# Layer-1 input projection start-up: prefetch of the first two residual tiles, weight load in eight transfers, interleaved weight split

A Trainium2 kernel in raw Bass, reviewed for correctness before it was run.

## The reference

~~~python
import jax, jax.numpy as jnp
from jax import lax
import numpy as np
D_MODEL = 1024
BATCH = 1
SEQ = 2048
DEPTH = 2
HEAD_DIM = 64
BLK = 128
ROPE_THETA = 500000.0
ROT_DIM = HEAD_DIM // 4
EPS = 1e-6
SGU_GROUPS = 8
SGU_WIDTH = SGU_GROUPS * HEAD_DIM
SGU_CHUNK = 128
DIL_GROUPS = ((128, 1), (512, 4), (2048, 16))
DIL_HPG = 4
DIL_HEADS = DIL_HPG * len(DIL_GROUPS)
DIL_WIDTH = DIL_HEADS * HEAD_DIM
SWA_Q_HEADS = 16
SWA_KV_HEADS = 2
SWA_WINDOW = 128
N_GROUPS = 4
EXPERTS_PER_GROUP = 8
N_EXPERTS = N_GROUPS * EXPERTS_PER_GROUP
EXPERT_FF = 256
TOP_K = 2
MOE_BLOCK = 128
N_EVEN = (DEPTH + 1) // 2
N_ODD = DEPTH // 2
IN_EVEN = 2 * SGU_WIDTH + 3 * DIL_WIDTH
OUT_EVEN = SGU_WIDTH + DIL_HPG * HEAD_DIM
EVEN_SPLITS = (SGU_WIDTH, 2 * SGU_WIDTH, 2 * SGU_WIDTH + DIL_WIDTH, 2 * SGU_WIDTH + 2 * DIL_WIDTH)
IN_ODD = (SWA_Q_HEADS + 2 * SWA_KV_HEADS) * HEAD_DIM
OUT_ODD = SWA_Q_HEADS * HEAD_DIM
ODD_SPLITS = (SWA_Q_HEADS * HEAD_DIM, (SWA_Q_HEADS + SWA_KV_HEADS) * HEAD_DIM)
kernel_name = "hybrid_sgu_dilated_swa_sink_hmoe"
def rms_norm(x, g):
    xf = x.astype(jnp.float32)
    y = xf * lax.rsqrt(jnp.mean(xf * xf, axis=-1, keepdims=True) + EPS)
    return (y * g.astype(jnp.float32)).astype(x.dtype)
def rope_tables(positions):
    inv = ROPE_THETA ** (-jnp.arange(0, ROT_DIM, 2, dtype=jnp.float32) / ROT_DIM)
    ang = positions.astype(jnp.float32)[..., None] * inv
    return jnp.cos(ang)[:, :, None, :], jnp.sin(ang)[:, :, None, :]
def partial_rope(x, cos, sin):
    xf = x.astype(jnp.float32)
    half = ROT_DIM // 2
    x1, x2, rest = xf[..., :half], xf[..., half:ROT_DIM], xf[..., ROT_DIM:]
    out = jnp.concatenate([x1 * cos - x2 * sin, x2 * cos + x1 * sin, rest], axis=-1)
    return out.astype(x.dtype)
def qk_prep(t, g, cos, sin):
    return partial_rope(rms_norm(t, g), cos, sin)
def banded_attention(q, k, v, max_rel, sinks=None):
    B, L, H, Dh = q.shape
    Hk = k.shape[2]
    rep = H // Hk
    nb = L // BLK
    qb = q.reshape(B, nb, BLK, Hk, rep, Dh)
    kb = k.reshape(B, nb, BLK, Hk, Dh)
    vb = v.reshape(B, nb, BLK, Hk, Dh)
    pad = ((0, 0), (1, 0), (0, 0), (0, 0), (0, 0))
    kk = jnp.concatenate([jnp.pad(kb, pad)[:, :-1], kb], axis=2)
    vv = jnp.concatenate([jnp.pad(vb, pad)[:, :-1], vb], axis=2)
    s = jnp.einsum('bnqgrd,bnkgd->bngrqk', qb, kk,
                   preferred_element_type=jnp.float32) * (Dh ** -0.5)
    i = jnp.arange(BLK)[:, None]
    j = jnp.arange(2 * BLK)[None, :]
    rel = BLK + i - j
    kpos = jnp.arange(nb)[:, None, None] * BLK + j[None] - BLK
    mask = ((rel >= 0) & (rel <= max_rel))[None] & (kpos >= 0)
    s = jnp.where(mask[None, :, None, None], s, -jnp.inf)
    m = jnp.max(s, axis=-1, keepdims=True)
    if sinks is not None:
        sk = sinks.astype(jnp.float32).reshape(1, 1, Hk, rep, 1, 1)
        m = jnp.maximum(m, sk)
    p = jnp.exp(s - m)
    denom = jnp.sum(p, axis=-1, keepdims=True)
    if sinks is not None:
        denom = denom + jnp.exp(sk - m)
    o = jnp.einsum('bngrqk,bnkgd->bnqgrd', (p / denom).astype(v.dtype), vv)
    lse = (m + jnp.log(denom))[..., 0]
    lse = lse.transpose(0, 1, 4, 2, 3).reshape(B, L, H)
    return o.reshape(B, L, H, Dh), lse
def dilated_attention(q, k, v):
    B, S, _, Dh = q.shape
    outs, lses = [], []
    for g, (window, dil) in enumerate(DIL_GROUPS):
        hs = slice(g * DIL_HPG, (g + 1) * DIL_HPG)
        L = S // dil
        Lp = -(-L // BLK) * BLK
        def to_sub(t):
            t = t[:, :, hs].reshape(B, L, dil, DIL_HPG, Dh).transpose(0, 2, 1, 3, 4)
            t = t.reshape(B * dil, L, DIL_HPG, Dh)
            return jnp.pad(t, ((0, 0), (0, Lp - L), (0, 0), (0, 0)))
        o, lse = banded_attention(to_sub(q), to_sub(k), to_sub(v), window // dil)
        o = o[:, :L].reshape(B, dil, L, DIL_HPG, Dh).transpose(0, 2, 1, 3, 4).reshape(B, S, DIL_HPG, Dh)
        lse = lse[:, :L].reshape(B, dil, L, DIL_HPG).transpose(0, 2, 1, 3).reshape(B, S, DIL_HPG)
        outs.append(o)
        lses.append(lse)
    alpha = jax.nn.softmax(jnp.stack(lses), axis=0)
    return jnp.einsum('gbsh,gbshd->bshd', alpha.astype(q.dtype), jnp.stack(outs))
def spatial_gating(u, v, g_norm, w_s, b_s):
    B, S, _ = u.shape
    u = jax.nn.gelu(u)
    v = rms_norm(jax.nn.gelu(v), g_norm)
    vc = v.reshape(B, S // SGU_CHUNK, SGU_CHUNK, SGU_GROUPS, HEAD_DIM)
    w = w_s * jnp.tril(jnp.ones((SGU_CHUNK, SGU_CHUNK), dtype=w_s.dtype))
    s = jnp.einsum('gts,bcsgd->bctgd', w, vc) + b_s.T[:, :, None]
    return u * s.reshape(B, S, SGU_WIDTH)
def even_mixer(h, cos, sin, w_in, w_out, sgu_norm, sgu_w, sgu_b, qn, kn):
    B, S, _ = h.shape
    u, v, q, k, val = jnp.split(h @ w_in, EVEN_SPLITS, axis=-1)
    a = spatial_gating(u, v, sgu_norm, sgu_w, sgu_b)
    q = qk_prep(q.reshape(B, S, DIL_HEADS, HEAD_DIM), qn, cos, sin)
    k = qk_prep(k.reshape(B, S, DIL_HEADS, HEAD_DIM), kn, cos, sin)
    b = dilated_attention(q, k, val.reshape(B, S, DIL_HEADS, HEAD_DIM)).reshape(B, S, -1)
    return jnp.concatenate([a, b], axis=-1) @ w_out
def odd_mixer(h, cos, sin, w_in, w_out, qn, kn, sinks):
    B, S, _ = h.shape
    q, k, v = jnp.split(h @ w_in, ODD_SPLITS, axis=-1)
    q = qk_prep(q.reshape(B, S, SWA_Q_HEADS, HEAD_DIM), qn, cos, sin)
    k = qk_prep(k.reshape(B, S, SWA_KV_HEADS, HEAD_DIM), kn, cos, sin)
    v = v.reshape(B, S, SWA_KV_HEADS, HEAD_DIM)
    o, _ = banded_attention(q, k, v, SWA_WINDOW - 1, sinks)
    return o.reshape(B, S, -1) @ w_out
def hier_moe(h, w_rg, b_rg, w_re, b_re, w_gate, w_up, w_down):
    B, S, D = h.shape
    T = B * S
    x = h.reshape(T, D)
    xf = x.astype(jnp.float32)
    lg = xf @ w_rg.astype(jnp.float32) + b_rg.astype(jnp.float32)
    gi = jnp.argmax(lg, axis=-1)
    p_top = jnp.take_along_axis(jax.nn.softmax(lg, axis=-1), gi[:, None], axis=-1)
    le = jnp.einsum('td,gde->tge', xf, w_re.astype(jnp.float32)) + b_re.astype(jnp.float32)
    idx = jnp.broadcast_to(gi[:, None, None], (T, 1, EXPERTS_PER_GROUP))
    le = jnp.take_along_axis(le, idx, axis=1)[:, 0]
    top_p, top_i = lax.top_k(jax.nn.softmax(le, axis=-1), TOP_K)
    gate = p_top * top_p / jnp.sum(top_p, axis=-1, keepdims=True)
    eid = gi[:, None] * EXPERTS_PER_GROUP + top_i
    P = T * TOP_K
    flat_e = eid.reshape(-1)
    flat_tok = jnp.repeat(jnp.arange(T, dtype=jnp.int32), TOP_K)
    order = jnp.argsort(flat_e)
    se, stok, sw = flat_e[order], flat_tok[order], gate.reshape(-1)[order]
    counts = jnp.bincount(flat_e, length=N_EXPERTS)
    padded = (counts + MOE_BLOCK - 1) // MOE_BLOCK * MOE_BLOCK
    pad_end = jnp.cumsum(padded)
    pad_start = pad_end - padded
    start = jnp.cumsum(counts) - counts
    dest = pad_start[se] + (jnp.arange(P) - start[se])
    R = P + N_EXPERTS * MOE_BLOCK
    nblk = R // MOE_BLOCK
    buf = jnp.zeros((R, D), x.dtype).at[dest].set(x[stok])
    blk_e = jnp.clip(jnp.searchsorted(pad_end, jnp.arange(nblk) * MOE_BLOCK, side='right'),
                     0, N_EXPERTS - 1)
    def run_block(args):
        xb, e = args
        hid = jax.nn.silu(xb @ w_gate[e]) * (xb @ w_up[e])
        return hid @ w_down[e]
    out = lax.map(run_block, (buf.reshape(nblk, MOE_BLOCK, D), blk_e)).reshape(R, D)
    y = jax.ops.segment_sum(out[dest] * sw[:, None].astype(out.dtype), stok, num_segments=T)
    return y.reshape(B, S, D)
def setup_inputs(seed: int = 0) -> dict:
    key = jax.random.key(seed)
    ks = jax.random.split(key, 24)
    f32 = jnp.float32
    def nrm(k, shape, scale):
        return jax.random.normal(k, shape, f32) * scale
    def gain(k, shape):
        return 1.0 + 0.02 * jax.random.normal(k, shape, f32)
    x = jax.random.normal(ks[0], (BATCH, SEQ, D_MODEL), f32)
    positions = jnp.broadcast_to(jnp.arange(SEQ, dtype=jnp.int32), (BATCH, SEQ))
    return {
        "x": x,
        "positions": positions,
        "norm_mix": gain(ks[1], (DEPTH, D_MODEL)),
        "norm_ffn": gain(ks[2], (DEPTH, D_MODEL)),
        "w_in_even": nrm(ks[3], (N_EVEN, D_MODEL, IN_EVEN), D_MODEL ** -0.5),
        "w_out_even": nrm(ks[4], (N_EVEN, OUT_EVEN, D_MODEL), OUT_EVEN ** -0.5),
        "sgu_norm": gain(ks[5], (N_EVEN, SGU_WIDTH)),
        "sgu_w": nrm(ks[6], (N_EVEN, SGU_GROUPS, SGU_CHUNK, SGU_CHUNK), SGU_CHUNK ** -0.5),
        "sgu_b": 1.0 + 0.1 * jax.random.normal(ks[7], (N_EVEN, SGU_GROUPS, SGU_CHUNK), f32),
        "qn_dil": gain(ks[8], (N_EVEN, HEAD_DIM)),
        "kn_dil": gain(ks[9], (N_EVEN, HEAD_DIM)),
        "w_in_odd": nrm(ks[10], (N_ODD, D_MODEL, IN_ODD), D_MODEL ** -0.5),
        "w_out_odd": nrm(ks[11], (N_ODD, OUT_ODD, D_MODEL), OUT_ODD ** -0.5),
        "qn_swa": gain(ks[12], (N_ODD, HEAD_DIM)),
        "kn_swa": gain(ks[13], (N_ODD, HEAD_DIM)),
        "sinks": nrm(ks[14], (N_ODD, SWA_Q_HEADS), 0.5),
        "w_router_g": nrm(ks[15], (DEPTH, D_MODEL, N_GROUPS), D_MODEL ** -0.5),
        "b_router_g": nrm(ks[16], (DEPTH, N_GROUPS), 0.01),
        "w_router_e": nrm(ks[17], (DEPTH, N_GROUPS, D_MODEL, EXPERTS_PER_GROUP), D_MODEL ** -0.5),
        "b_router_e": nrm(ks[18], (DEPTH, N_GROUPS, EXPERTS_PER_GROUP), 0.01),
        "w_gate": nrm(ks[19], (DEPTH, N_EXPERTS, D_MODEL, EXPERT_FF), D_MODEL ** -0.5),
        "w_up": nrm(ks[20], (DEPTH, N_EXPERTS, D_MODEL, EXPERT_FF), D_MODEL ** -0.5),
        "w_down": nrm(ks[21], (DEPTH, N_EXPERTS, EXPERT_FF, D_MODEL), EXPERT_FF ** -0.5),
    }
def reference(x, positions, norm_mix, norm_ffn, w_in_even, w_out_even, sgu_norm, sgu_w, sgu_b,
              qn_dil, kn_dil, w_in_odd, w_out_odd, qn_swa, kn_swa, sinks,
              w_router_g, b_router_g, w_router_e, b_router_e, w_gate, w_up, w_down):
    cos, sin = rope_tables(positions)
    h = x
    for layer in range(DEPTH):
        i = layer // 2
        hn = rms_norm(h, norm_mix[layer])
        if layer % 2 == 0:
            h = h + even_mixer(hn, cos, sin, w_in_even[i], w_out_even[i], sgu_norm[i],
                               sgu_w[i], sgu_b[i], qn_dil[i], kn_dil[i])
        else:
            h = h + odd_mixer(hn, cos, sin, w_in_odd[i], w_out_odd[i], qn_swa[i], kn_swa[i],
                              sinks[i])
        h = h + hier_moe(rms_norm(h, norm_ffn[layer]), w_router_g[layer], b_router_g[layer],
                         w_router_e[layer], b_router_e[layer], w_gate[layer], w_up[layer],
                         w_down[layer])
    return h
_drawn_inputs = setup_inputs
def setup_inputs(seed=0):
    import zlib
    import numpy as np
    out = dict(_drawn_inputs(seed))
    spreads = {}
    factors = {'sgu_norm': 2.764,
     'qn_dil': 5.533,
     'kn_dil': 6.302,
     'qn_swa': 6.319,
     'kn_swa': 8.0,
     'sinks': 200.0,
     'b_router_g': 3.314}
    for name, (base, spread) in spreads.items():
        noise = np.random.default_rng([zlib.crc32(name.encode()), seed]).standard_normal(out[name].shape)
        drawn = base * np.exp(spread * noise) if base else spread * noise
        out[name] = __import__('jax').numpy.asarray(drawn.astype(out[name].dtype))
    for name, factor in factors.items():
        out[name] = (out[name] * factor).astype(out[name].dtype)
    return out
~~~

## The kernel before

This version passed the check below.

Parts that the change does not touch are left out, as marked.

~~~python
import concourse.bass as bass
from concourse import mybir
from contextlib import ExitStack, contextmanager
import numpy as np
F32 = mybir.dt.float32
F32R = mybir.dt.float32r
BF16 = mybir.dt.bfloat16
I32 = mybir.dt.int32
ACT = mybir.ActivationFunctionType
ALU = mybir.AluOpType
AX = mybir.AxisListType.X
P = 128
T = 2048
D = 1024
DK = D // P
NT = T // P
HD = 64
ROT = HD // 4
HALF = ROT // 2
THETA = 500000.0
EPS = 1e-6
SCALE = HD ** -0.5
SGU = 512
SG = 8
DIL = ((1, 16), (4, 4), (16, 1))
NDH = 12
DW = NDH * HD
QUAD = 4 * HD
GROUPS, EPG = 4, 8
NE = GROUPS * EPG
FF = 256
NL = GROUPS + NE
NBMAX = 68
NEG = -1e30
BIG = 1e6
# ... lines 36 to 38 left out
class Step:
# ... lines 40 to 47 left out
    def slot(self, m):
        return self.j % m
    def turn(self, m):
        return self.i * (self.u // m) + self.j // m
def until(eng, count, k):
# ... lines 53 to 73 left out
def looped(eng, total, u, tail, step, chain=None, per=0, head=0):
# ... lines 75 to 87 left out
    for n in range(rounds * u, total):
        step(Step(n // u, n % u, u))
def rows(ap, n):
    v = ap.rearrange("(n p) c -> n p c", p=P)
    if isinstance(n, int):
        return v[n]
    return v[bass.ds(n, 1)].rearrange("a p c -> (a p) c")
class Kernel:
    def __init__(self, nc, ins, out):
        self.nc, self.x, self.out = nc, ins, out
        self.ctx = ExitStack()
    def dram(self, name, shape, dt=F32):
        return self.nc.dram_tensor(name, shape, dt).ap()
    @contextmanager
    def phase(self, name):
        sems = []
        with ExitStack() as s:
            def sb(n, shape, dt=F32):
                return s.enter_context(self.nc.sbuf_tensor(f"{name}_{n}", shape, dt))
            def sem(n):
                sems.append(self.nc.alloc_semaphore(name=f"{name}_{n}"))
                return sems[-1]
            yield sb, sem, s.enter_context(self.nc.Block())
        self.nc.clear_and_free_semaphores(sems)
        self.nc.all_engine_barrier()
    def build(self):
        nc = self.nc
        with self.ctx:
            keep = lambda n, shape, dt=F32: self.ctx.enter_context(nc.sbuf_tensor(n, shape, dt))
            self.ident = keep("ident", [P, P])
            self.masks = keep("masks", [P, 2, 3 * P], BF16)
            self.before = keep("before", [P, P], BF16)
            self.onesb = keep("onesb", [P, P], BF16)
            self.expert_w = keep("expert_w", [P, 2, DK * 2 * FF + 2 * D])
            self.who = keep("who", [P, NBMAX], I32)
            self.where = keep("where", [P, NBMAX], I32)
            self.gates = keep("gates", [P, 1 + NBMAX])
            self.block_e = keep("block_e", [1, NBMAX], I32)
            self.ends_i = keep("ends_i", [1, NE + 2], I32)
            self.ps = self.ctx.enter_context(nc.psum_tensor("ps", [P, 4096], F32))
            self.tick = self.ctx.enter_context(nc.semaphore("tick_pool"))
            self.tick_pe = self.ctx.enter_context(nc.semaphore("tick_pe"))
            self.tick_sp = self.ctx.enter_context(nc.semaphore("tick_sp"))
            self.weights_in = [self.ctx.enter_context(nc.semaphore(f"weights_in{i}")) for i in range(8)]
            self.up_in, self.down_in = ([[self.ctx.enter_context(nc.semaphore(f"{n}{l}{i}")) for i in range(2)] for l in range(2)]
                                        for n in ("up_in", "down_in"))
            self.rope_d = self.dram("rope_d", [T, ROT])
            self.hnT_d = self.dram("hnT_d", [T, 2 * D])
            self.q_d = self.dram("q_d", [T, D])
            self.k_d = self.dram("k_d", [T, DW])
            self.v_d = self.dram("v_d", [T, DW])
            self.a_d = self.dram("a_d", [T, SGU])
            self.o_d = self.dram("o_d", [T, 3 * (QUAD + 8)])
            self.k1_d = self.dram("k1_d", [T, 4 * HD])
            self.v1_d = self.dram("v1_d", [T, 2 * HD])
            self.o1_d = self.dram("o1_d", [T, D])
            self.h_d = [self.dram("h_d", [T, D]), self.out]
            self.y_d = self.dram("y_d", [2 * T, D])
            self.hn_d = [self.dram(f"hn{i}_d", [T, D]) for i in range(2)]
            flat = self.expert_w[:, :, :].rearrange("p s c -> p (s c)")
            slots = flat.rearrange("p (s k n) -> p s k n", s=3, k=DK)
            even = self.x["w_in_even"].rearrange("a (p k) n -> p (a k) n", k=DK)
            self.w_in_qk = flat.rearrange("p (k n) -> p k n", k=DK)
            self.w_in_odd = flat[:, 0:DK * 1280].rearrange("p (k n) -> p k n", k=DK)
            self.pieces = {
                "gate": [(even[:, :, c:c + n], slots[:, i % 3, :, 0:n], at, n, self.weights_in[i])
                         for i, (c, at, n) in enumerate(((0, 0, 512), (512, 512, 512), (2560, 1024, 384), (2944, 1408, 384)))],
                "qk": [(None, self.w_in_qk[:, :, c:c + 512], c, 512, self.weights_in[4]) for c in (0, 512, 1024)],
                "all": [(None, self.w_in_odd[:, :, c:c + n], c, n, self.weights_in[5]) for c, n in ((0, 512), (512, 512), (1024, 256))],
            }
            project_in(self, "gate")
            project_in(self, "qk")
            for layer in range(2):
                with nc.sbuf_tensor(f"out_w{layer}", [P, 8 * D], F32) as self.out_w:
                    NK = (6, DK)[layer]
                    self.w_out = self.out_w[:, 0:NK * D].rearrange("p (k n) -> p k n", k=NK)
                    self.lg = self.out_w[:, 0:NT * NL].rearrange("p (n c) -> p n c", n=NT)
                    if layer == 1:
                        project_in(self, "all")
                    attend(self, layer)
                    project_out(self, layer)
                    route_and_experts(self, layer)
def setup(K, sem, scratch, table):
# ... lines 171 to 204 left out
    def angles(v):
# ... lines 206 to 224 left out
        own_.link(nc.vector.tensor_scalar(rest, rest, 3.1415925, -3.1415925, ALU.min, ALU.max))
        nc.vector.scalar_tensor_tensor(ang, rest, -1.0, rest, ALU.mult, ALU.max).then_inc(tab, 1)
    def sines(a):
        a.wait_ge(tab, 1)
        nc.scalar.activation(table[:, :, 0:HALF], ang, ACT.Sin, scale=-1.0, bias=quarter).then_inc(sin_done, 1)
        nc.scalar.activation(table[:, :, HALF:ROT], rest, ACT.Sin).then_inc(sin_done, 1)
    return load, store, identities, masks, angles, sines, stored
def project_in(K, part):
# ... lines 233 to 238 left out
    G = len(groups)
    NQK = 2 * NDH if even else 18
    NQ = NDH if even else 16
    QKW = NQK * HD
    by_group = [(c0 // HD, min((c0 + wd) // HD, NQK)) for c0, wd in groups]
    VW = DW if even else 2 * HD
    nb = 1 if gating else 2
    stores = 4 if part == "all" else 2
    with K.phase(f"in_{part}") as (sb, sem, block):
# ... lines 248 to 289 left out
        ws_turned, ws_out = sem("ws_turned"), sem("ws_out")
        params = 2 * qk_too + 3 * gating
        gain_in, ident_set = sem("gain_in"), sem("ident_set")
        if gating:
# ... lines 294 to 296 left out
        mix = ps[:, 3072:3072 + SGU]
        def bank(gi):
            return ps[:, 1024 + 512 * gi:1024 + 512 * gi + groups[gi][1]]
        @block.sync
        def _(sp):
            def load(s):
                j, n = s.slot(2), s.n
                if kept:
                    if not isinstance(n, int) or n >= 2:
                        alone(sp, grp, (n - 1) * G, K.tick_sp)
                    sp.dma_start(hnT[:, j, :, :, :].rearrange("p h k c -> p (h k c)").bitcast(F32), rows(K.hnT_d, n)).then_inc(hnT_in[j], 16)
                    return
                if even:
                    alone(sp, turned, n - 1, K.tick_sp)
                    sp.dma_start(xt[:, j, :], rows(K.x["x"].rearrange("a t c -> (a t) c"), n)).then_inc(x_in[j], 16)
                    return
                if not isinstance(n, int) or n >= 2:
                    alone(sp, summed, n - 1, K.tick_sp)
                for r, src in enumerate((K.h_d[0], K.y_d[0:T], K.y_d[T:2 * T])):
                    sp.dma_start(terms[:, j, r, :], rows(src, n)).then_inc(x_in[j], 16)
            def store_sum(s):
                alone(sp, summed, s.n + 1, K.tick_sp)
                sp.dma_start(rows(K.h_d[0], s.n), xt[:, s.slot(2), :]).then_inc(sum_st[s.slot(2)], 16)
            def keep(s):
                alone(sp, x_low, s.n + 1, K.tick_sp)
                sp.dma_start(rows(K.hnT_d, s.n), hnT[:, s.slot(2), :, :, :].rearrange("p h k c -> p (h k c)").bitcast(F32)).then_inc(hnT_st[s.slot(2)], 16)
            def load_cs(s):
                sp.dma_start(cs[:, s.slot(2), :], rows(K.rope_d, s.n)).then_inc(cs_in[s.slot(2)], 16)
            def store(s):
                issue(s)
                sp.wait_ge(st, s.n * (16 * stores) + 16 * stores)
                sp.sem_inc(stored.sem, 1)
            def issue(s):
                b, n = s.slot(nb), s.n
                if gating:
                    alone(sp, act_out, n * G + G, K.tick_sp)
                    sp.dma_start(rows(K.v_d, n), val_[:, b, :]).then_inc(st, 16)
                    alone(sp, gated, n + 1, K.tick_sp)
                    sp.dma_start(rows(K.a_d, n), av[:, :]).then_inc(st, 16)
                    return
                alone(sp, roped, n + 1, K.tick_sp)
                sp.dma_start(rows(K.q_d[:, 0:NQ * HD], n), qk_[:, b, 0:NQ * HD]).then_inc(st, 16)
                if even:
                    sp.dma_start(rows(K.k_d, n), qk_[:, b, DW:2 * DW]).then_inc(st, 16)
                    return
                for dup in range(2):
                    sp.dma_start(rows(K.k1_d, n).rearrange("p (h d c) -> p h d c", h=2, d=2)[:, :, dup, :],
                                 qk_[:, b, D:D + 2 * HD].rearrange("p (h c) -> p h c", h=2)).then_inc(st, 16)
                sp.dma_start(rows(K.v1_d, n), val_[:, b, :]).then_inc(st, 16)
            def step(s):
                if s.plus(2).within(NT):
                    load(s.plus(2))
                if gating:
                    keep(s)
                if not even and s.plus(1).within(NT):
                    store_sum(s.plus(1))
                if gating:
                    store(s)
                elif not isinstance(s.n, int) or s.n >= 1:
                    store(s.plus(-1))
                    if s.plus(1).within(NT):
                        load_cs(s.plus(1))
            def load_piece(n):
                src, place, _, _, there = pieces[n]
                sp.dma_start(place, src).then_inc(there, 16)
            sp.sem_inc(stored.sem, stored.credit)
            sp.wait_ge(ready, 1)
            s0, s1 = Step(0, 0, 2), Step(0, 1, 2)
            load(s0)
            if gating:
                load_positions(sp)
            if not kept:
                sp.dma_start(gain[:, :], K.x["norm_mix"][layer:layer + 1].broadcast_to([P, D])).then_inc(gain_in, 16)
            if qk_too:
                for i, name in enumerate(("qn_dil", "kn_dil") if even else ("qn_swa", "kn_swa")):
                    sp.dma_start(qk_gain[:, i, :], K.x[name].broadcast_to([P, HD])).then_inc(par_in, 16)
                load_cs(s0)
                load_cs(s1)
            if gating:
                load_piece(0)
                sp.dma_start(v_gain[:, :], K.x["sgu_norm"].broadcast_to([P, SGU])).then_inc(par_in, 16)
                sp.dma_start(ws[:, :, :], K.x["sgu_w"].rearrange("a g t c -> t (a g) c")).then_inc(par_in, 16)
                sp.dma_start(bs[:, :], K.x["sgu_b"].rearrange("a g t -> (a g) t")).then_inc(par_in, 16)
            if not gating:
                load(s1)
            if gating:
                load_piece(1)
                load(s1)
                load_piece(2)
                sp.wait_ge(w_low, 1)
                load_piece(3)
                store_table(sp)
                sp.wait_ge(w_low, G)
                sp.dma_start(K.w_in_qk, K.x["w_in_even"].rearrange("a (p k) n -> p (a k) n", k=DK)[:, :, 2 * SGU:2 * SGU + 2 * DW]
                             ).then_inc(K.weights_in[4], 16)
            if not even:
                store_sum(s0)
            looped(sp, NT, 2, 2, step, head=1)
            if qk_too:
                store(Step(NT // 2 - 1, 1, 2))
            if gating:
# ... lines 398 to 401 left out
        def _(a):
            def square(s):
                if kept:
                    return
                j = s.slot(2)
                if even:
                    a.wait_ge(x_in[j], s.turn(2) * 16 + 16)
                else:
                    until(a, summed, s.n + 1)
# ... lines 411 to 415 left out
            def turn_out(s):
                if kept:
                    return
                until(a, turned, s.n + 1)
                if gating and (not isinstance(s.n, int) or s.n >= 2):
                    a.wait_ge(hnT_st[s.slot(2)], s.turn(2) * 16)
                nc.scalar.activation(hnT[:, s.slot(2), 0, :, :], tp.rearrange("p (k c) -> p k c", k=DK), ACT.Copy).then_inc(x_high.sem, 1)
            def group_out(s, gi):
                c0, wd = groups[gi]
                b = s.slot(nb)
                until(a, grp, s.n * G + gi + 1)
                if gating and gi < 2:
                    if gi == 0:
                        until(a, gated, s.n)
                    nc.scalar.activation((u, v)[gi][:, :], bank(gi), ACT.Gelu_apprx_tanh).then_inc(act_out.sem, 1)
                    return
                if gi == (2 if gating else 0):
                    until(a, stored, s.n - nb + 1)
                if gating:
                    nc.scalar.activation(val_[:, b, c0 - 2 * SGU:c0 - 2 * SGU + wd], bank(gi), ACT.Copy).then_inc(act_out.sem, 1)
                elif not even and gi == 2:
                    nc.scalar.activation(qk_[:, b, D:D + 2 * HD], bank(gi)[:, 0:2 * HD], ACT.Copy)
                    nc.scalar.activation(val_[:, b, :], bank(gi)[:, 2 * HD:4 * HD], ACT.Copy).then_inc(act_out.sem, 1)
                else:
                    nc.scalar.activation(qk_[:, b, c0:c0 + wd], bank(gi), ACT.Copy).then_inc(act_out.sem, 1)
            def step(s):
                if s.plus(1).within(NT) and not (gating and isinstance(s.n, int) and s.n == 0):
                    square(s.plus(1))
                group_out(s, 0)
                group_out(s, 1)
                if s.plus(1).within(NT):
                    turn_out(s.plus(1))
                for gi in range(2, G):
                    group_out(s, gi)
            def split(piece):
                _, place, c0, wd, there = piece
                a.wait_ge(there, 16)
                nc.scalar.activation(w[:, 0, :, c0:c0 + wd], place, ACT.Copy).then_inc(w_high, 1)
            a.sem_inc(act_out.sem, act_out.credit)
            a.sem_inc(sum_x.sem, sum_x.credit)
            early = {"gate": 0, "qk": 1, "all": G}[part]
            for piece in pieces[:early]:
                split(piece)
            square(Step(0, 0, 2))
            if gating:
                sines(a)
                split(pieces[0])
                early = 1
            if part == "qk":
                split(pieces[1])
                early = 2
            turn_out(Step(0, 0, 2))
            if gating:
                split(pieces[1])
                square(Step(0, 1, 2))
                early = 2
            for piece in pieces[early:]:
                split(piece)
            looped(a, NT, 2, 2, step, head=1 if gating else 0)
        @block.gpsimd
        def _(g):
            own_ = Chain(g, pool_own, K.tick)
            if gating:
                identities(g)
# ... lines 480 to 485 left out
            def rms_tile(s):
                if kept:
                    return
                j = s.slot(2)
# ... lines 490 to 496 left out
            def step(s):
                if s.plus(1).within(NT):
                    rms_tile(s.plus(1))
                if gating and isinstance(s.n, int) and s.n == 0:
                    masks(g)
                if gating:
                    alone(g, sum_v, s.n + 1, K.tick)
                    rms(own_, rv[:, :], ssv[:, :], SGU, rms_v)
                elif not isinstance(s.n, int) or s.n >= 1:
                    rms_heads(s.plus(-1))
            rms_tile(Step(0, 0, 2))
            if gating:
# ... lines 509 to 511 left out
                g.sem_inc(power_set, 1)
            looped(g, NT, 2, 2, step, own_, 1 if kept else 3, head=1)
            if qk_too:
                for part, (h0, h1) in enumerate(by_group):
                    rms_heads(Step(NT // 2 - 1, 1, 2), part, h0, h1)
        @block.tensor
        def _(pe):
            def turn(s):
                if kept:
                    return
                until(pe, xn_done, s.n + 1)
                until(pe, x_low, s.n)
                src = xn[:, s.slot(2), :].rearrange("p (c k) -> p k c", k=DK)
                for k in range(DK):
                    last = nc.tensor.transpose(tp[:, k * P:(k + 1) * P], src[:, k, :], K.ident[:, :])
                last.then_inc(turned.sem, 1)
            def group(s, gi):
                c0, wd = groups[gi]
                until(pe, act_out, (s.n - 1) * G + gi + 1)
                pe.wait_ge(w_high if kept else w_low, gi + 1)
                for a, b in terms_of:
                    if a == 1 and gi == 0 and not kept:
                        until(pe, x_low, s.n + 1)
                    if b == 1 and kept:
                        pe.wait_ge(w_low, gi + 1)
                    for k in range(DK):
                        last = nc.tensor.matmul(bank(gi), hnT[:, s.slot(2), a, k, :], w[:, b, k, c0:c0 + wd],
                                                start=(a + b + k == 0), stop=((a, b) == terms_of[-1] and k == DK - 1))
                last.then_inc(grp.sem, 1)
            def step(s):
                if kept:
                    pe.wait_ge(hnT_in[s.slot(2)], s.turn(2) * 16 + 16)
                else:
                    until(pe, x_high, s.n + 1)
                group(s, 0)
                group(s, 1)
                if s.plus(1).within(NT):
                    turn(s.plus(1))
                for gi in range(2, G):
                    group(s, gi)
                if gating:
                    until(pe, vn_done, s.n + 1)
# ... lines 554 to 559 left out
            if gating:
                pe.wait_ge(ident_set, 1)
            turn(Step(0, 0, 2))
            if gating:
                pe.wait_ge(par_in, 16 * params)
                for c in range(SG):
                    nc.tensor.transpose(ps[:, 1024 + c * P:1024 + (c + 1) * P], ws[:, c, :], K.ident[:, :]).then_inc(ws_turned, 1)
                nc.tensor.transpose(ps[:, 3072:3072 + SG], bs[:, :], K.ident[0:SG, 0:SG]).then_inc(ws_turned, 1)
                pe.wait_ge(ws_out, SG + 1)
                pe.wait_ge(power_set, 1)
            looped(pe, NT, 2, 2, step)
        @block.vector
        def _(v_):
            own_ = Chain(v_, own)
            for c in (xn_done, gated, x_low):
                v_.sem_inc(c.sem, c.credit)
            v_.sem_inc(ready, 1)
            def add_terms(s):
                j = s.slot(2)
                v_.wait_ge(x_in[j], s.turn(2) * 48 + 48)
                if not isinstance(s.n, int) or s.n >= 2:
                    v_.wait_ge(sum_st[j], s.turn(2) * 16)
                own_.link(nc.vector.tensor_tensor(xt[:, j, :], terms[:, j, 0, :], terms[:, j, 1, :], ALU.add))
                nc.vector.tensor_tensor(xt[:, j, :], xt[:, j, :], terms[:, j, 2, :], ALU.add).then_inc(summed.sem, 1)
            def norm(s):
                if kept:
                    return
                j = s.slot(2)
                until(v_, rms_x, s.n + 1)
                if not even:
                    until(v_, turned, s.n - 1)
                nc.vector.scalar_tensor_tensor(xn[:, j, :], xt[:, j, :], rx[:, j:j + 1], gain[:, :], ALU.mult, ALU.mult).then_inc(xn_done.sem, 1)
            def turn_out(s):
                if kept:
                    return
                j = s.slot(2)
# ... lines 596 to 598 left out
            def square_heads(s, groups_out=G, h0=0, h1=NQK):
                until(v_, act_out, s.n * G + groups_out)
                at = slice(h0 * HD, h1 * HD)
                qk = qk_[:, s.slot(nb), at]
                own_.link(nc.vector.tensor_tensor(sq[:, at], qk, qk, ALU.mult))
                nc.vector.tensor_reduce(ssq[:, h0:h1], sq[:, at].rearrange("p (h c) -> p h c", c=HD), AX, ALU.add).then_inc(sum_q.sem, 1)
            def norm_rotate(s, part=0, h0=0, h1=NQK, last=True):
# ... lines 606 to 614 left out
                j = s.slot(2)
                v_.wait_ge(cs_in[j], s.turn(2) * 16 + 16)
                wide = [P, n, HALF]
                cos = cs[:, j, 0:HALF].unsqueeze(1).broadcast_to(wide)
# ... lines 619 to 628 left out
            def v_norm(s):
# ... lines 630 to 634 left out
                nc.vector.scalar_tensor_tensor(v[:, :], v[:, :], rv[:, 0:1], v_gain[:, :], ALU.mult, ALU.mult).then_inc(vn_done.sem, 1)
            def gate(s):
                until(v_, mixed, s.n + 1)
                own_.link(nc.vector.tensor_tensor(av[:, :].rearrange("p (c d) -> p c d", c=SG),
# ... lines 639 to 641 left out
            def step(s):
                heads_too = qk_too and (not isinstance(s.n, int) or s.n >= 1)
                if heads_too:
                    square_heads(s.plus(-1))
                if s.plus(1).within(NT) and not (gating and isinstance(s.n, int) and s.n == 0):
                    norm(s.plus(1))
                if gating:
                    v_norm(s)
                if heads_too:
                    norm_rotate(s.plus(-1))
                if s.plus(1).within(NT):
                    turn_out(s.plus(1))
                if gating:
                    gate(s)
                if not even and s.plus(2).within(NT):
                    add_terms(s.plus(2))
            def rest(n):
                _, place, c0, wd, _ = pieces[n]
                v_.wait_ge(w_high, n + 1)
                nc.vector.tensor_tensor(w[:, 1, :, c0:c0 + wd], place, w[:, 0, :, c0:c0 + wd].bitcast(F32),
                                        ALU.subtract).then_inc(w_low, 1)
            if qk_too:
                rest(0)
            if not even:
                add_terms(Step(0, 0, 2))
            if gating:
                angles(v_)
            if not kept:
                v_.wait_ge(gain_in, 16)
            if not gating:
                v_.wait_ge(par_in, 16 * params)
            norm(Step(0, 0, 2))
            if gating:
                v_.wait_ge(ws_turned, SG + 1)
                for c in range(SG):
                    nc.vector.tensor_copy(ws[:, c, :], ps[:, 1024 + c * P:1024 + (c + 1) * P]).then_inc(ws_out, 1)
                nc.vector.tensor_copy(bsT[:, :], ps[:, 3072:3072 + SG]).then_inc(ws_out, 1)
            rest(1 if qk_too else 0)
            turn_out(Step(0, 0, 2))
            if not even:
                add_terms(Step(0, 1, 2))
            if gating:
                rest(1)
                norm(Step(0, 1, 2))
            for n in range(2, G):
                rest(n)
            if gating:
                v_.wait_ge(par_in, 16 * params)
                v_.wait_ge(table_stored, 16)
            looped(v_, NT, 2, 2, step, own_, 2 if gating else 10 if even else 11, head=1)
            if qk_too:
                end = Step(NT // 2 - 1, 1, 2)
                def squares(part):
                    square_heads(end, part + 1, *by_group[part])
                def rest_of(part):
                    norm_rotate(end, part, *by_group[part], part == G - 1)
# ... lines 698 to 702 left out
def attend(K, layer):
    nc, ps = K.nc, K.ps
    even = layer == 0
    OW = QUAD + 8 if even else QUAD
    R = 8 if even else 4
    U = 6
    SW = 2 * P if even else 2 * P + 1
    L = 2 if even else 4
# ... lines 711 to 717 left out
    N, C = len(steps), len(blocks)
    JS = 1 if even else 4
    QW = QUAD if even else D
    VW = QUAD if even else 2 * HD
# ... lines 722 to 726 left out
    with K.phase(f"att{layer}") as (sb, sem, block):
# ... lines 728 to 730 left out
        T_ = sb("T", [P, 4, 2, P])
# ... lines 732 to 755 left out
        def _(sp):
# ... lines 757 to 759 left out
            for c, (g, dil, r, b) in enumerate(blocks):
# ... lines 761 to 768 left out
                if c == 3:
                    sp.dma_start(K.w_out, K.x[("w_out_even", "w_out_odd")[layer]].rearrange("a (p k) n -> p (a k) n", k=(6, DK)[layer])
                                 ).then_inc(K.weights_in[6 + layer], 16)
        @block.gpsimd
        def _(g_):
# ... lines 774 to 784 left out
        def _(pe):
            def turn(n):
                c, j, slot, first = steps[n]
                i = c % R
# ... lines 789 to 955 left out
def project_out(K, layer):
    nc, ps = K.nc, K.ps
    even = layer == 0
    NK = 6 if even else DK
    GW = QUAD + 8
    loads = 2 if even else 1
    with K.phase(f"out{layer}") as (sb, sem, block):
# ... lines 963 to 993 left out
        def _(sp):
# ... lines 995 to 1004 left out
            def load_h(s):
                j, n = s.slot(2), s.n
                alone(sp, added, n - 1, K.tick_sp)
                src = K.x["x"].rearrange("a t c -> (a t) c") if even else K.h_d[0]
                sp.dma_start(ht[:, j, :], rows(src, n)).then_inc(h_in[j], 16)
            def load(s):
                j, n = s.slot(2), s.n
                if not isinstance(n, int) or n >= 2:
                    alone(sp, c_turned, n - 1, K.tick_sp)
                if even:
                    sp.dma_start(cat[:, j, 0:SGU], rows(K.a_d, n)).then_inc(x_in[j], 16)
                    sp.dma_start(ot[:, j, :, :].rearrange("p g c -> p (g c)"), rows(K.o_d, n)).then_inc(x_in[j], 16)
                else:
                    sp.dma_start(cat[:, j, :], rows(K.o1_d, n)).then_inc(x_in[j], 16)
            def step(s):
                n, j = s.n, s.slot(2)
                if s.plus(2).within(NT):
                    load(s.plus(2))
                alone(sp, added, n + 1, K.tick_sp)
                sp.dma_start(rows(K.h_d[layer][0:T], n), h2[:, j, :]).then_inc(st, 16)
                if s.plus(2).within(NT):
                    load_h(s.plus(2))
                alone(sp, normed, n + 1, K.tick_sp)
                sp.dma_start(rows(K.hn_d[layer], n), hn[:, j, :]).then_inc(st, 16)
                sp.wait_ge(st, n * 32 + 32)
                sp.sem_inc(stored.sem, 1)
# ... lines 1031 to 1046 left out
        def _(pe):
            def turn_cat(s):
# ... lines 1049 to 1051 left out
                else:
                    pe.wait_ge(x_in[j], s.turn(2) * 16 + 16)
                until(pe, c_low, s.n)
                src = cat[:, j, :].rearrange("p (c k) -> p k c", k=NK)
# ... lines 1056 to 1058 left out
            def project_first(s):
                until(pe, c_high, 1)
                until(pe, added, 0)
                for half in range(2):
                    at = slice(512 * half, 512 * (half + 1))
                    pe.wait_ge(w_high, half + 1)
                    for a, b in ((0, 0), (0, 1), (1, 0)):
                        if b == 1:
                            pe.wait_ge(w_low, half + 1)
                        if half == 0 and a == 1:
                            until(pe, c_low, 1)
# ... lines 1070 to 1120 left out
        def _(a):
            if even:
                def weights(s):
                    until(a, diffed, s.n + 1)
                    nc.scalar.activation(wt[:, :, :], dm[:, :, :], ACT.Exp).then_inc(weighed.sem, 1)
            a.wait_ge(K.weights_in[6 if even else 7], 16)
            for half in range(2):
                at = slice(512 * half, 512 * (half + 1))
                nc.scalar.activation(w[:, 0, :, at], K.w_out[:, :, at], ACT.Copy).then_inc(w_high, 1)
            if even:
                weights(Step(0, 0, 2))
# ... lines 1132 to 1158 left out
        def _(v_):
# ... lines 1160 to 1163 left out
            def join(s):
                j = s.slot(2)
                v_.wait_ge(x_in[j], s.turn(2) * (16 * loads) + 16 * loads)
                if not even:
                    return
# ... lines 1169 to 1193 left out
            def add(s):
                j = s.slot(2)
                v_.wait_ge(h_in[j], s.turn(2) * 16 + 16)
                until(v_, proj, s.n + 1)
                until(v_, stored, s.n - 1)
# ... lines 1199 to 1219 left out
            s0 = Step(0, 0, 2)
            def rest(half):
                at = slice(512 * half, 512 * (half + 1))
                v_.wait_ge(w_high, half + 1)
                nc.vector.tensor_tensor(w[:, 1, :, at], K.w_out[:, :, at], w[:, 0, :, at].bitcast(F32), ALU.subtract).then_inc(w_low, 1)
            rest(0)
            join(s0)
# ... lines 1227 to 1288 left out
def route(K, layer, sb, sem, rows_at, ends_set, aimed, experts_set):
    nc, ps = K.nc, K.ps
    CH = 8
    CHUNKS = 2 * NT // CH
# ... lines 1293 to 1354 left out
    def on_vector(v):
        V = nc.vector
# ... lines 1357 to 1451 left out
    def experts_of_blocks(v):
        V = nc.vector
# ... lines 1454 to 1463 left out
def experts(K, layer, sb, sem, rows_at, ends_set, aimed, experts_set, experts_of_blocks):
    nc, ps = K.nc, K.ps
    GU, EW = DK * 2 * FF, DK * 2 * FF + 2 * D
    PIECE = 1024
    GU_PIECES, D_PIECES = GU // PIECE, (EW - GU) // PIECE
# ... lines 1469 to 1487 left out
    def end_of(eng, at, least=1, most=64):
        src = K.ends_i[0:1, at:at + 1] if isinstance(at, int) else K.ends_i[0:1, bass.ds(at, 1)]
        return eng.value_load(src, min_val=least, max_val=most)
    def half(t, m):
        return t[:, m % 2, :] if isinstance(m, int) else t[:, bass.ds(m % 2, 1), :].rearrange("p a c -> p (a c)")
    def in_turn(eng, first_block, block):
        def pair(i, is_first, is_last):
            for j in range(2):
                e = i * 2 + j
                m0 = 0 if is_first and j == 0 else end_of(eng, e)
                first_block(i, j, m0, not (is_first and j == 0), not (is_last and j == 1))
                end = end_of(eng, e + 1)
                with eng.If(end > m0 + 1):
# ... lines 1501 to 1506 left out
    def on_sync(sp):
        def load(i, j):
            if not (isinstance(i, int) and i == 0 and j == 0):
                alone(sp, Count(d_low), (i * 2 + j) * D_PIECES, K.tick_sp)
                load_down(K, sp, layer, i * 2 + j + 1, 1 - j)
            load_up(K, sp, layer, i * 2 + j + 2, j, lambda n: alone(
                sp, Count(gu_low), (i * 2 + j) * GU_PIECES + (n + 1) * GU_PIECES // 2, K.tick_sp))
        for j in range(2):
            load(0, j)
        with sp.Fori(1, NE // 2 - 1) as i:
            for j in range(2):
                load(i, j)
        alone(sp, Count(d_low), (NE - 2) * D_PIECES, K.tick_sp)
        load_down(K, sp, layer, NE - 1, 1)
        if layer == 0:
            sp.wait_ge(gu_low, NE * GU_PIECES)
            sp.wait_ge(d_low, NE * D_PIECES)
            sp.dma_start(K.w_in_odd, K.x["w_in_odd"].rearrange("a (p k) n -> p (a k) n", k=DK)).then_inc(K.weights_in[5], 16)
    def on_gpsimd(g):
        def column(table, m):
            return table[:, m:m + 1] if isinstance(m, int) else table[:, bass.ds(m, 1)]
        def aim(m, s):
            nc.gpsimd.tensor_copy(who[:, s:s + 1], column(K.who, m)).then_inc(who_set.sem, 1)
            alone(g, who_set, m + 1, K.tick)
        def gather(s):
            nc.gpsimd.indirect_dma_start(xg[:, s, :], None, K.hn_d[layer],
                                         bass.IndirectOffsetOnAxis(ap=who[:, s:s + 1], axis=0),
                                         bounds_check=T - 1, oob_is_err=False).then_inc(gathered[s], 16)
        def fetch(p, s):
            m = p * 2 + s
            aim(m + 2, s)
            alone(g, x_turned, m + 1, K.tick)
            gather(s)
# ... lines 1540 to 1699 left out
    def on_vector(v):
        v.sem_inc(hid_done.sem, hid_done.credit)
        def rest(j, n, done):
            at = slice(n * PIECE, (n + 1) * PIECE)
            nc.vector.tensor_tensor(parts[:, j, 1, at], K.expert_w[:, j, at], parts[:, j, 0, at].bitcast(F32),
# ... lines 1705 to 1751 left out
NAMES = ["x", "positions", "norm_mix", "norm_ffn", "w_in_even", "w_out_even", "sgu_norm", "sgu_w", "sgu_b",
         "qn_dil", "kn_dil", "w_in_odd", "w_out_odd", "qn_swa", "kn_swa", "sinks", "w_router_g", "b_router_g",
         "w_router_e", "b_router_e", "w_gate", "w_up", "w_down"]
def kernel(**inputs):
# ... lines 1756 to 1759 left out
    for name in NAMES:
        a = np.ascontiguousarray(inputs[name])
        arrays[f"in_{name}"] = a
        ins[name] = nc.dram_tensor(f"in_{name}", a.shape, mybir.dt.from_np(a.dtype), kind="ExternalInput").ap()
    out = nc.dram_tensor("out", (T + P, D), F32, kind="ExternalOutput").ap()
# ... lines 1765 to 1768 left out
~~~

## The change

The change shortens the start of the layer-1 input projection. At the end of the layer-0 expert phase the sync engine loads `w_in_odd` in eight transfers, then fetches the first two residual tiles into the part of `out_w` where `terms[:, j, 0, :]` will lie. The projection then loads only the two expert terms for those tiles. Its weight split is interleaved with the first norm and transpose, and the tensor engine starts on the high weight half without waiting for the low half.

~~~diff
--- before.py
+++ after.py
@@ -128,8 +128,9 @@
             self.tick = self.ctx.enter_context(nc.semaphore("tick_pool"))
             self.tick_pe = self.ctx.enter_context(nc.semaphore("tick_pe"))
             self.tick_sp = self.ctx.enter_context(nc.semaphore("tick_sp"))
             self.weights_in = [self.ctx.enter_context(nc.semaphore(f"weights_in{i}")) for i in range(8)]
+            self.h_early = self.ctx.enter_context(nc.semaphore("h_early"))
             self.up_in, self.down_in = ([[self.ctx.enter_context(nc.semaphore(f"{n}{l}{i}")) for i in range(2)] for l in range(2)]
                                         for n in ("up_in", "down_in"))
             self.rope_d = self.dram("rope_d", [T, ROT])
             self.hnT_d = self.dram("hnT_d", [T, 2 * D])
@@ -312,8 +313,10 @@
                     return
                 if not isinstance(n, int) or n >= 2:
                     alone(sp, summed, n - 1, K.tick_sp)
                 for r, src in enumerate((K.h_d[0], K.y_d[0:T], K.y_d[T:2 * T])):
+                    if r == 0 and isinstance(n, int) and n < 2:
+                        continue
                     sp.dma_start(terms[:, j, r, :], rows(src, n)).then_inc(x_in[j], 16)
             def store_sum(s):
                 alone(sp, summed, s.n + 1, K.tick_sp)
                 sp.dma_start(rows(K.h_d[0], s.n), xt[:, s.slot(2), :]).then_inc(sum_st[s.slot(2)], 16)
@@ -377,8 +380,10 @@
                 sp.dma_start(v_gain[:, :], K.x["sgu_norm"].broadcast_to([P, SGU])).then_inc(par_in, 16)
                 sp.dma_start(ws[:, :, :], K.x["sgu_w"].rearrange("a g t c -> t (a g) c")).then_inc(par_in, 16)
                 sp.dma_start(bs[:, :], K.x["sgu_b"].rearrange("a g t -> (a g) t")).then_inc(par_in, 16)
             if not gating:
+                if not even:
+                    sp.wait_ge(x_in[0], 32)
                 load(s1)
             if gating:
                 load_piece(1)
                 load(s1)
@@ -448,21 +453,21 @@
                 for gi in range(2, G):
                     group_out(s, gi)
             def split(piece):
                 _, place, c0, wd, there = piece
-                a.wait_ge(there, 16)
+                a.wait_ge(there, 16 if even else 16 * DK)
                 nc.scalar.activation(w[:, 0, :, c0:c0 + wd], place, ACT.Copy).then_inc(w_high, 1)
             a.sem_inc(act_out.sem, act_out.credit)
             a.sem_inc(sum_x.sem, sum_x.credit)
-            early = {"gate": 0, "qk": 1, "all": G}[part]
+            early = {"gate": 0, "qk": 1, "all": 1}[part]
             for piece in pieces[:early]:
                 split(piece)
             square(Step(0, 0, 2))
             if gating:
                 sines(a)
                 split(pieces[0])
                 early = 1
-            if part == "qk":
+            if not gating:
                 split(pieces[1])
                 early = 2
             turn_out(Step(0, 0, 2))
             if gating:
@@ -527,13 +532,13 @@
                 last.then_inc(turned.sem, 1)
             def group(s, gi):
                 c0, wd = groups[gi]
                 until(pe, act_out, (s.n - 1) * G + gi + 1)
-                pe.wait_ge(w_high if kept else w_low, gi + 1)
+                pe.wait_ge(w_low if gating else w_high, gi + 1)
                 for a, b in terms_of:
                     if a == 1 and gi == 0 and not kept:
                         until(pe, x_low, s.n + 1)
-                    if b == 1 and kept:
+                    if b == 1 and not gating:
                         pe.wait_ge(w_low, gi + 1)
                     for k in range(DK):
                         last = nc.tensor.matmul(bank(gi), hnT[:, s.slot(2), a, k, :], w[:, b, k, c0:c0 + wd],
                                                 start=(a + b + k == 0), stop=((a, b) == terms_of[-1] and k == DK - 1))
@@ -575,9 +580,11 @@
                 v_.sem_inc(c.sem, c.credit)
             v_.sem_inc(ready, 1)
             def add_terms(s):
                 j = s.slot(2)
-                v_.wait_ge(x_in[j], s.turn(2) * 48 + 48)
+                v_.wait_ge(x_in[j], s.turn(2) * 48 + 32)
+                if isinstance(s.n, int) and s.n < 2:
+                    v_.wait_ge(K.h_early, 32)
                 if not isinstance(s.n, int) or s.n >= 2:
                     v_.wait_ge(sum_st[j], s.turn(2) * 16)
                 own_.link(nc.vector.tensor_tensor(xt[:, j, :], terms[:, j, 0, :], terms[:, j, 1, :], ALU.add))
                 nc.vector.tensor_tensor(xt[:, j, :], xt[:, j, :], terms[:, j, 2, :], ALU.add).then_inc(summed.sem, 1)
@@ -659,9 +666,9 @@
                 _, place, c0, wd, _ = pieces[n]
                 v_.wait_ge(w_high, n + 1)
                 nc.vector.tensor_tensor(w[:, 1, :, c0:c0 + wd], place, w[:, 0, :, c0:c0 + wd].bitcast(F32),
                                         ALU.subtract).then_inc(w_low, 1)
-            if qk_too:
+            if kept:
                 rest(0)
             if not even:
                 add_terms(Step(0, 0, 2))
             if gating:
@@ -675,11 +682,12 @@
                 v_.wait_ge(ws_turned, SG + 1)
                 for c in range(SG):
                     nc.vector.tensor_copy(ws[:, c, :], ps[:, 1024 + c * P:1024 + (c + 1) * P]).then_inc(ws_out, 1)
                 nc.vector.tensor_copy(bsT[:, :], ps[:, 3072:3072 + SG]).then_inc(ws_out, 1)
-            rest(1 if qk_too else 0)
+            rest(1 if kept else 0)
             turn_out(Step(0, 0, 2))
             if not even:
+                rest(1)
                 add_terms(Step(0, 1, 2))
             if gating:
                 rest(1)
                 norm(Step(0, 1, 2))
@@ -1520,9 +1528,13 @@
         load_down(K, sp, layer, NE - 1, 1)
         if layer == 0:
             sp.wait_ge(gu_low, NE * GU_PIECES)
             sp.wait_ge(d_low, NE * D_PIECES)
-            sp.dma_start(K.w_in_odd, K.x["w_in_odd"].rearrange("a (p k) n -> p (a k) n", k=DK)).then_inc(K.weights_in[5], 16)
+            odd = K.x["w_in_odd"].rearrange("a (p k) n -> p (a k) n", k=DK)
+            for k in range(DK):
+                sp.dma_start(K.w_in_odd[:, k, :], odd[:, k, :]).then_inc(K.weights_in[5], 16)
+            for j in range(2):
+                sp.dma_start(K.out_w[:, 3 * j * D:(3 * j + 1) * D], rows(K.h_d[0], j)).then_inc(K.h_early, 16)
     def on_gpsimd(g):
         def column(table, m):
             return table[:, m:m + 1] if isinstance(m, int) else table[:, bass.ds(m, 1)]
         def aim(m, s):
~~~

## The check

The check is the build for the chip, then a run in the instruction-level simulator with its race detector on. The run must end, and the outputs must be finite and agree with the reference within bounds. The ways it can end:

A. it passes
B. a data race: two accesses to the same memory (SBUF, PSUM or DRAM) that nothing orders, a PSUM bank conflict among them
C. a semaphore race: a wait that different increments can meet, or an increment or clear that is not ordered with a wait and can change what the wait sees
D. deadlock or hang: instructions wait on each other for ever, whether the build finds the cycle, the simulator stops, or the run times out
E. NaN or inf turns up in an output or on the way
F. wrong values: finite, but they differ from the reference by more than the check allows
G. a read of memory that was never written or still holds another tile's data, or an access out of bounds
H. the build refuses the kernel: no space, an operand or instruction that the hardware rules do not allow, or a check of the builder such as low-precision accumulation
I. the chip stops the program with an error

## The review, before the run

**Weight semaphore.** `weights_in[5]` now receives 8 × 16 = 128. `split` waits `16 if even else 16 * DK`, which is 128 for "all" and still 16 for the single-transfer "gate" and "qk" pieces. The Trainium skill (DMA: Bandwidth & Descriptors) says only the full count proves that data landed, and 128 is the full count. The vector engine's `rest` reads `place` only after `w_high`, so it is covered. Each `odd[:, k, :]` is [128, 1280], matching `K.w_in_odd[:, k, :]`.

**`x_in` counts.** Tiles 0 and 1 skip r = 0, so the first turn of each slot gives 32 and later turns give 48. After turn t the total is 48t + 32, exactly the new wait `s.turn(2) * 48 + 32`. Turn 1 needs 80 = 32 + 48, so no partial set passes. Tile 2's load follows `summed >= 1`, so it cannot feed the first wait. The new `sp.wait_ge(x_in[0], 32)` depends only on the two transfers of `load(s0)`.

**`h_early`.** Two transfers give 32, and both early `add_terms` calls wait for 32. Tiles 0 and 1 are Python ints in `load` and in `add_terms`, so the two conditions agree. The semaphore is kernel-wide and is not in a phase's cleared list.

**DRAM order.** Rows 0 and 1 of `h_d[0]` are written in `project_out`, which waits on `st` before its phase ends. `store_sum` overwrites them after `summed`, which follows `h_early`. Both directions are ordered.

**`out_w` during the layer-0 expert phase.** `w_out` was read in the previous phase, behind the barrier. `lg` covers columns 0–575 and overlaps the first prefetch (0–1023). Routing reads it before the experts run. The prefetch follows `gu_low >= NE * GU_PIECES` and `d_low >= NE * D_PIECES`, increments made by the vector engine late in the expert stream. An expert buffer hidden in the prefetched columns of `out_w` would race here, because the last expert's blocks may still run. None is shown.

**Start-up order for "all".**
- Scalar: `split(0)`, `square(0)`, `split(1)`, `turn_out(0)`, `split(2)`.
- Vector: `add_terms(0)`, `norm(0)`, `rest(0)`, `turn_out(0)`, `rest(1)`, `add_terms(1)`, `rest(2)`.
- `square(0)` needs `add_terms(0)`, which needs only transfers. `rest(1)` needs `split(1)`, which stands before scalar `turn_out(0)`. `rest(2)` needs `split(2)`, which follows a transpose that needs only `norm(0)`. No cycle appears.
- Each piece is split and subtracted once, in order, so `gi + 1` remains the right count.
- "qk" keeps `rest(0)`, `rest(1)`, `rest(2)`; "gate" keeps its old order.

**Tensor engine.** "all" now waits `w_high` before a group and `w_low` where `b == 1`. The low activation half still waits `x_low`. The banks at 1024 and above are separate from the transpose area, and accumulation flags are unchanged. Chain link counts per loop step are unchanged.

**Least trusted place.** The prefetch writes through layer 0's `out_w0`, and the reader uses `terms` in layer 1, after that allocation closed and `out_w1` opened. This needs three things:
- `terms` must be a (j, r, c) view at column 0 of `out_w`. The offset `3 * j * D` fits that view: j = 1 gives 3072. A budget supports it: `w` is 80 KiB, `hnT` 16, `expert_w` 48, `out_w` 32, `xt` 8, `gain` 4 and `qk` 9, which leaves no room for a separate 24 KiB `terms`.
- Both `out_w` allocations must get the same address. They have equal size and open on the same kept tensors after all phase buffers close.
- The simulator must judge the bytes by address and not by allocation name. If it ties them to `out_w0`, the first `add_terms` is refused as a stale read.

Nothing writes those columns between the prefetch and `add_terms`. The arithmetic is unchanged: h + y0 + y1.

Chances: A 61, B 9, C 3, D 4, E 3, F 4, G 13, H 2, I 1.

Forecast: A

## The result

The version read memory that it had not written, or went out of bounds.

~~~text
RuntimeError: Attempt to read data for sbuf tensor out_w1 (id: 117) accessed memory that's potentially conflicting with
  - out_w0 (line 162, 
~~~

## The repair

A later version passed the same check. Against the failing version:

~~~diff
--- before.py
+++ after.py
@@ -152,20 +152,20 @@
             self.w_in_odd = flat[:, 0:DK * 1280].rearrange("p (k n) -> p k n", k=DK)
             self.pieces = {
                 "gate": [(even[:, :, c:c + n], slots[:, i % 3, :, 0:n], at, n, self.weights_in[i])
                          for i, (c, at, n) in enumerate(((0, 0, 512), (512, 512, 512), (2560, 1024, 384), (2944, 1408, 384)))],
                 "qk": [(None, self.w_in_qk[:, :, c:c + 512], c, 512, self.weights_in[4]) for c in (0, 512, 1024)],
                 "all": [(None, self.w_in_odd[:, :, c:c + n], c, n, self.weights_in[5]) for c, n in ((0, 512), (512, 512), (1024, 256))],
             }
             project_in(self, "gate")
             project_in(self, "qk")
-            for layer in range(2):
-                with nc.sbuf_tensor(f"out_w{layer}", [P, 8 * D], F32) as self.out_w:
+            with nc.sbuf_tensor("out_w", [P, 8 * D], F32) as self.out_w:
+                for layer in range(2):
                     NK = (6, DK)[layer]
                     self.w_out = self.out_w[:, 0:NK * D].rearrange("p (k n) -> p k n", k=NK)
                     self.lg = self.out_w[:, 0:NT * NL].rearrange("p (n c) -> p n c", n=NT)
                     if layer == 1:
                         project_in(self, "all")
                     attend(self, layer)
                     project_out(self, layer)
                     route_and_experts(self, layer)
 def setup(K, sem, scratch, table):
~~~

## Why

**The fault.** The change carries data across the life of one SBUF allocation into another. In the failing version `build` opens the buffer inside the layer loop:

`with nc.sbuf_tensor(f"out_w{layer}", [P, 8 * D], F32) as self.out_w:`

Layer 0 therefore works on a tensor named `out_w0`. When that `with` ends the allocation is closed, and layer 1 opens a second tensor, `out_w1`.

**Order of events.**
- At the end of the layer-0 expert phase, sync runs `sp.dma_start(K.out_w[:, 3 * j * D:(3 * j + 1) * D], rows(K.h_d[0], j))` for j = 0 and 1. `K.out_w` is then `out_w0`, and the writes cover columns 0–1023 and 3072–4095.
- The `with` closes `out_w0` and opens `out_w1`.
- In `project_in(self, "all")`, `load` skips r = 0 for tiles 0 and 1 (`if r == 0 and isinstance(n, int) and n < 2: continue`). Only r = 1 and r = 2 are written there.
- `add_terms(Step(0, 0, 2))` reads `terms[:, j, 0, :]`. No line shown has written those bytes as `out_w1`; the prefetch wrote them as `out_w0`.

The simulator refuses such a read: "Attempt to read data for sbuf tensor out_w1 (id: 117) accessed memory that's potentially conflicting with" `out_w0`. The message gives line 162 for `out_w0`. Counted from the repair's hunk header, line 162 of the failing file is the `with nc.sbuf_tensor(f"out_w{layer}", ...)` line.

The earlier version passed because `load` wrote all three terms of every tile before `add_terms` read them.

**The repair.** It moves the `with` outside the loop and names the buffer once: `with nc.sbuf_tensor("out_w", [P, 8 * D], F32) as self.out_w:` followed by `for layer in range(2):`. Writer and reader now use the same tensor, and it stays open between the layers.

This is a cure of the ownership fault and more than a silenced message. That the prefetch writes the memory which layer 1's buffer occupies now follows from the code. Before, it depended on two separate allocations receiving the same address.

The cost in space is small by the code shown: nothing visible runs between the two layers, and `project_in` for "gate" and "qk" still runs before the buffer opens.

The lines for `NK`, `self.w_out`, `self.lg` and the calls do not change in effect. The repair leaves the transfer counts, the `h_early` and `x_in` waits and the new split order as they were. The later version passed with them, so none of them caused this failure.

**Not settled.** The message is cut off and names no instruction, and the definition of `terms` is left out. That the first `add_terms` is the refused read is inferred from the skipped transfer and the prefetch offsets. The message implies that the two allocations overlap; the part shown does not print their addresses.

## On a chip

Probably no harm on a chip, if both allocations had the same address: the bytes would still hold the prefetched tiles, `add_terms` waits for `h_early` at 32, and no line shown writes those columns in between. Had the second allocation landed elsewhere, layer 1 would have added whatever lay there and given wrong values without an error. This rests on the code and the overlap that the message reports; no chip run is shown.

## The review in hindsight

The review named the cause and chose another letter. Under its least trusted place it wrote: "If it ties them to `out_w0`, the first `add_terms` is refused as a stale read." It then gave G only 13 and forecast A.

The step that went wrong is the condition "The simulator must judge the bytes by address and not by allocation name." It was listed as a need and then taken as met, though no line supports it. The work on equal addresses and on "Nothing writes those columns" answers whether the bytes are physically there. It does not answer whether the reading tensor was ever written.

The code showed that before any run. The name `f"out_w{layer}"` inside `for layer in range(2)` makes two tensors with separate lives. The new `continue` removes the only transfer into r = 0 for tiles 0 and 1 after the second opens.

The code also offers a contrast. `expert_w`, which carries the prefetched `w_in_odd` into layer 1, comes from `keep` and lives for the whole build. The new `h_early` semaphore was given that long life as well, while the buffer it announces was not.

The counts of `x_in`, `h_early` and `weights_in[5]` and the start-up order were judged safe. The later version, which leaves them as they are, passed.

## What to carry to other kernels

When a change prefetches data for a later phase, find the allocation that the write names and the allocation that the read names, and check that they are one tensor that stays open between the two. Equal size and a likely equal address are not enough: the simulator refused bytes written under a closed tensor. Where a change drops a load because an earlier transfer has already brought the data, check that the buffer's scope, like the semaphore's, spans both the write and the read, and widen it if it does not.
